# A change to a kernel

A Trainium2 kernel in Tile for eight cores. Each change is traced through the code before it is run; then its result is given, and at the end why.

## The inputs

From the reference program:

~~~python
D_MODEL = 1024
BATCH = 1
SEQ = 512
DEPTH = 2
HEAD_DIM = 64
EPS = 1e-6
NEG_INF = -1e30
GRID_W = 64
A_HEADS = 8
A_KV_HEADS = 2
A_GROUP = A_HEADS // A_KV_HEADS
Q_BLOCK = 128
ROPE_THETA = 10000.0
B_GROUPS = 3
B_HEADS_PER_GROUP = 4
B_HEADS = B_GROUPS * B_HEADS_PER_GROUP
B_WINDOWS = (128, 512, 2048)
B_DILATIONS = (1, 4, 16)
N_BUCKETS = 32
MAX_DISTANCE = 1024
C_HEADS = 8
C_HEAD_DIM = 64
C_INNER = C_HEADS * C_HEAD_DIM
C_GROUPS = 2
C_STATE = 128
C_CONV = 5
C_CHUNK = 128
A_Q = A_HEADS * HEAD_DIM
A_KV = A_KV_HEADS * HEAD_DIM
A_OUT = A_Q
B_QKV = B_HEADS * HEAD_DIM
B_OUT = B_HEADS_PER_GROUP * HEAD_DIM
C_BC = C_GROUPS * C_STATE
C_XBC = C_INNER + 2 * C_BC
N_BRANCH = 3
SPLIT_WIDTHS = (A_Q, A_KV, A_KV, A_OUT,
                B_QKV, B_QKV, B_QKV, B_OUT,
                C_INNER, C_INNER, C_BC, C_BC, C_HEADS, C_HEADS,
                N_BRANCH * D_MODEL)
D_IN_PROJ = sum(SPLIT_WIDTHS)
kernel_name = "hybrid_gated_parallel_encoder"
~~~

The reference program's inputs, by name, type and shape, before any split over the cores:

~~~text
x: bfloat16 [1, 512, 1024]
c: bfloat16 [1, 1024]
norm_w: bfloat16 [2, 1024]
w_ada: bfloat16 [2, 1024, 3072]
b_ada: bfloat16 [2, 3072]
w_in: bfloat16 [2, 1024, 8464]
b_gate: bfloat16 [2, 3072]
q_norm_a: bfloat16 [2, 64]
k_norm_a: bfloat16 [2, 64]
q_norm_b: bfloat16 [2, 64]
k_norm_b: bfloat16 [2, 64]
rel_bias: bfloat16 [32, 12]
conv_w: bfloat16 [2, 5, 1024]
conv_b: bfloat16 [2, 1024]
a_log: bfloat16 [2, 2, 8]
dt_bias: bfloat16 [2, 2, 8]
d_skip: bfloat16 [2, 8]
ssm_norm_w: bfloat16 [2, 512]
w_proj_a: bfloat16 [2, 512, 1024]
w_proj_b: bfloat16 [2, 256, 1024]
w_proj_c: bfloat16 [2, 512, 1024]
w_out: bfloat16 [2, 1024, 1024]
~~~

## The kernel

This version passes the check below. Parts that the changes do not touch are left out, as marked.

~~~python
import math
import contextlib
import numpy as np
import ml_dtypes
from concourse import mybir, bass
BF = mybir.dt.bfloat16
FH = mybir.dt.float16
F32 = mybir.dt.float32
I32 = mybir.dt.int32
AF = mybir.ActivationFunctionType
ALU = mybir.AluOpType
AX = mybir.AxisListType
# ... lines 13 to 33 left out
def _consts():
# ... lines 35 to 57 left out
    for half, pos in ((0, t // 64), (1, t % 64)):
        ang = pos.astype(np.float32)[:, None] * freqs
        for pair in range(2):
            sl = slice(half * 32 + pair * 16, half * 32 + pair * 16 + 16)
# ... lines 62 to 73 left out
def kernel(tc, ins, outs):
    nc = tc.nc
    V, S, G, T = nc.vector, nc.scalar, nc.gpsimd, nc.tensor
    consts = {k: nc.inline_tensor(v, name="cst_" + k) for k, v in _consts().items()}
    win = ins["w_in"]
    out = outs[0]
    with contextlib.ExitStack() as st:
        PC = st.enter_context(tc.sbuf_pool(name="const", bufs=1))
        PW = st.enter_context(tc.sbuf_pool(name="wts", bufs=1))
        PB = st.enter_context(tc.sbuf_pool(name="work", bufs=1))
        PB2 = st.enter_context(tc.sbuf_pool(name="work2", bufs=2))
        PS = st.enter_context(tc.psum_pool(name="ps", bufs=1))
# ... lines 86 to 88 left out
        def pt(shape=(128, 512), dt=F32):
            return PS.tile(list(shape), dt, name="pt", tag="pt", bufs=2)
# ... lines 91 to 94 left out
        modg = [PC.tile([128, 8, 3], F32, name=f"modg{l}") for l in range(2)]
        halls = [PB.tile([128, 8, 512], FH, name=f"hall{l}") for l in range(2)]
# ... lines 97 to 102 left out
                                             sems=len(allbufs) + 10))
        stc.enter_context(tc.manual_schedule())
        semi = iter(cc.sems)
        def xchg(dst, src, **kw):
            sem = next(semi)
            inc = cc.remote_dma_broadcast_einops(dst, src, remote_sem=sem, **kw)
            cc.wait_inc(sem, inc, acquire=[dst])
        prmc = PC.tile([8, 128], BF, name="prmc")
        masks = PC.tile([128, 512], BF, name="masks")
        mge, mle, ident, flip = (masks[:, i * 128:(i + 1) * 128] for i in range(4))
        xin = PB.tile([64, 1024], BF, name="xin", tag="g3")
        wada = [PB.tile([128, 8, 384], BF, name=f"wada{l}", tag=f"t{l}") for l in range(2)]
        nc.sync.dma_start(out=masks[:], in_=consts["masks"][:, :])
        nc.sync.dma_start(out=xin[:], in_=ins["x"][0])
        nc.sync.dma_start(out=prmc[:], in_=ins["c"].rearrange("a (k f) -> (a k) f", f=128))
        for kh in range(2):
            nc.sync.dma_start(out=wada[0][:, kh * 4:kh * 4 + 4, :],
                              in_=ins["w_ada"][0, kh * 512:kh * 512 + 512, :].rearrange("(k p) n -> p k n", p=128))
        S.preload_act_table_set("natural_log_exp_and_others")
        prma = PC.tile([22, 128], BF, name="prma")
        G.dma_start(out=prma[0:16, :], in_=ins["norm_w"].rearrange("l (k f) -> (l k) f", f=128))
        G.dma_start(out=prma[16:22, :], in_=ins["b_ada"].rearrange("l (k f) -> (l k) f", f=128))
        epst = PC.tile([128, 2], F32, name="epst")
        V.memset(epst[:, 0:1], EPS)
        V.memset(epst[:, 1:2], 4 * EPS)
        nhalf = PC.tile([128, 5], F32, name="nhalf")
        V.memset(nhalf[:], -0.5)
        onesb = PC.tile([128, 128], BF, name="onesb")
        V.memset(onesb[:], 1.0)
# ... lines 132 to 138 stand in the diff
        ones2 = PC.tile([2, 512], F32, name="ones2")
        V.memset(ones2[:], 1.0)
        xpad = PB.tile([128, 516], BF, name="xpad")
        V.memset(xpad[:, 0:2], 0.0)
        V.memset(xpad[:, 514:516], 0.0)
        yB = PB.tile([64, 512], BF, name="yB")
        V.memset(yB[:], 0.0)
        pid = nc.sync.partition_id()
        c64 = pid * 64
        g64 = (pid & 4) * 16
        h64 = (pid & 6) * 32
        vpid = V.partition_id()
        vj = vpid & 1
        vj2 = vj * 2
        vg = vpid // 4
        spid = S.partition_id()
        gpid = G.partition_id()
        gj = gpid & 1
        S.dma_start(out=row[0:1, 0:4], in_=ins["a_log"].rearrange("l d h -> h (l d)")[bass.ds(spid, 1), :])
        S.dma_start(out=row[0:1, 4:8], in_=ins["dt_bias"].rearrange("l d h -> h (l d)")[bass.ds(spid, 1), :])
        cw = ins["conv_w"].rearrange("l d f -> (l d) f")
        G.dma_start(out=row[0:1, 138:266], in_=ins["k_norm_a"].rearrange("l f -> (l f)")[None, :])
        G.dma_start(
            out=tabs[0:32, :],
            in_=ins["rel_bias"].rearrange("b (g h) -> b g h", g=3)[:, :, bass.ds(gpid // 2, 1)].rearrange("b g h -> b (g h)"),
        )
        G.dma_start(out=prm[6:16, 0:64], in_=cw[:, bass.ds(gpid * 64, 64)])
        G.dma_start(out=prm[6:16, 64:128].rearrange("r (j x) -> r j x", x=16),
                    in_=cw[:, 512:1024].rearrange("r (j x) -> r j x", x=128)[:, :, bass.ds(gpid * 16, 16)])
        G.dma_start(out=cbr[:, 0:64], in_=ins["conv_b"][:, bass.ds(gpid * 64, 64)])
        G.dma_start(out=cbr[:, 64:128].rearrange("r (j x) -> r j x", x=16),
                    in_=ins["conv_b"][:, 512:1024].rearrange("r (j x) -> r j x", x=128)[:, :, bass.ds(gpid * 16, 16)])
        def small_params():
            S.dma_start(out=row[0:1, 8:10], in_=ins["d_skip"].rearrange("l h -> h l")[bass.ds(spid, 1), :])
            S.dma_start(out=row[0:1, 10:138], in_=ins["q_norm_a"].rearrange("l f -> (l f)")[None, :])
            S.dma_start(out=prm[0:6, :], in_=ins["b_gate"].rearrange("l (k f) -> (l k) f", f=128))
        def more_params():
            for l in range(2):
                G.dma_start(
# ... lines 178 to 185 stand in the diff
        def seg(dst, l, off, n):
            nc.sync.dma_start(out=dst, in_=win[l, :, bass.ds(off, n)].rearrange("(k p) n -> p k n", p=128))
        def load_w1(l, part):
            w1 = W[l]["w1"]
            if part == 0:
                seg(w1[:, :, 0:64], l, c64, 64)
                seg(w1[:, :, 64:128], l, g64 + 512, 64)
                seg(w1[:, :, 128:192], l, h64 + 2048, 64)
                seg(w1[:, :, 192:256], l, g64 + 640, 64)
            else:
                seg(W[l]["w1b"][:, :, 0:64], l, h64 + 2816, 64)
                nc.sync.dma_start(
                    out=W[l]["wd"][:], in_=win[l, :, 5376:5392].rearrange("(k p) n -> p k n", p=128))
        def pick_wd(l):
            V.tensor_copy(W[l]["w1b"][:, :, 64:66].rearrange("p k (d h) -> p k d h", h=1),
                          W[l]["wd"][:].rearrange("p k (d h) -> p k d h", d=2)[:, :, :, bass.ds(vpid, 1)])
        def load_wf(l):
            wf = W[l]["wf"]
            seg(wf[:, :, 0:64], l, c64 + 3840, 64)
            for j in range(4):
                seg(wf[:, :, 64 + 16 * j:80 + 16 * j], l, pid * 16 + (4864 + 128 * j), 16)
        def load_wf2(l):
            wf = W[l]["wf"]
            seg(wf[:, :, 128:192], l, c64 + 768, 64)
            seg(wf[:, :, 192:256], l, c64 + 4352, 64)
        def load_w2(l):
            w2 = W[l]["w2"]
            for g in range(3):
                seg(w2[:, :, g * 64:g * 64 + 64], l, h64 + (1280 + 256 * g), 64)
# ... lines 215 to 224 left out
        def load_proj(l, part, src):
            wp, wo = W[l]["wp"], W[l]["wo"]
            if part < 2:
# ... lines 228 to 230 left out
                for j in range(4):
                    nc.sync.dma_start(out=wp[:, o + j, :],
                                      in_=ins[name][l].rearrange("(r j p) n -> j r p n", j=4, p=16)[j])
            elif part == 2:
                gate(wp[:, 4, 0:1], src)
                for q in range(8):
                    nc.sync.dma_start(
                        out=wp[q * 16:q * 16 + 16, 4:8, :],
                        in_=ins["w_proj_b"][l, (q // 2) * 64:(q // 2) * 64 + 64, :].rearrange("(j p) n -> p j n", p=16))
            else:
                gate(wo[0:1, :, 0], src)
                for k in range(0, 8, 2):
                    nc.sync.dma_start(
                        out=wo[:, k:k + 2, :],
                        in_=ins["w_out"][l, k * 128:(k + 2) * 128, :].rearrange("(k p) n -> p k n", p=128))
        cth = PC.tile([128, 8], F32, name="cth")
        cact = PC.tile([128, 8], BF, name="cact")
        prmA = PC.tile([128, 22], F32, name="prmA")
        nw = prmA[:, 0:16].rearrange("p (l k) -> p l k", l=2)
        s1 = PC.tile([128, 2, 8], F32, name="s1")
        hgate = PC.tile([128, 2, 8], F32, name="hgate")
# ... lines 252 to 258 left out
        def mod_send(l, pm):
            mods = PC.tile([128, 3], F32, name=f"mods{l}")
            V.scalar_tensor_tensor(out=mods[:], in0=pm[:, 0:3], scalar=1.0,
                                   in1=prmA[:, 16 + 3 * l:19 + 3 * l], op0=ALU.mult, op1=ALU.add)
# ... lines 263 to 266 left out
        def mod_done(l):
            m = mod_of(l)
            V.scalar_tensor_tensor(out=s1[:, l, :], in0=m[:, 8:16], scalar=1.0, in1=nw[:, l, :], op0=ALU.add, op1=ALU.mult)
# ... lines 270 to 278 left out
        def warm(n):
            ps = acc()
            for i in range(n):
                T.matmul(ps[:], lhsT=ident, rhs=masks[:], start=(i == 0), stop=(i == n - 1))
        def row_rms(l, sq=None):
# ... lines 284 to 286 left out
            pr = pt((128, 64))
# ... lines 288 to 290 left out
            S.activation(out=rs[:], in_=pr[:], func=AF.Ln, scale=1.0 / 1024, bias=epst[:, 0:1])
            S.activation(out=rs[:], in_=rs[:], func=AF.Exp, scale=-0.5)
            return rs
        def send_h(l, make):
            h = PB.tile([128, 8, 64], FH, name="hloc")
            for ks in (slice(0, 2), slice(2, 4), slice(4, 8)):
# ... lines 297 to 299 left out
        pT = pt((128, 80), BF)
        T.transpose(pT[:, 0:8], prmc[:], ident[0:8, 0:8])
        S.activation(out=cth[:], in_=pT[:, 0:8], func=AF.Exp, scale=-1.0)
        V.tensor_scalar(out=cth[:], in0=cth[:], scalar1=1.0, scalar2=None, op0=ALU.add)
        V.reciprocal(out=cth[:], in_=cth[:])
        V.tensor_tensor(out=cact[:], in0=cth[:], in1=pT[:, 0:8], op=ALU.mult)
        pX = mm((128, 8, 64), BF)
        for k in range(8):
            T.transpose(pX[:, k, :], xin[:, k * 128:(k + 1) * 128], ident[0:64, 0:64])
        sq0 = PB.tile([128, 8, 64], BF, name="sqx")
        S.activation(out=sq0[:], in_=pX[:], func=AF.Square)
# ... lines 311 to 316 left out
        pT1 = pt((128, 80), BF)
        T.transpose(pT1[:, 0:22], prma[:], ident[0:22, 0:22])
        V.tensor_copy(prmA[:], pT1[:, 0:22])
        pm = mod_matmul(0)
        h0 = PB.tile([128, 8, 64], FH, name="hloc")
# ... lines 322 to 324 left out
        pieces = (slice(0, 2), slice(2, 4), slice(4, 8))
# ... lines 326 to 335 left out
        more_params()
        warm(7)
        gate(W[0]["wf"][0:1, 0, 0:256:16], h0[0:1, 7, 0:1])
        gate(W[0]["w2"][0:1, 0, 0:512:64], h0[0:1, 7, 0:1])
        gate(W[0]["wm"][0:1, 0, 0:1], h0[0:1, 7, 0:1])
        load_wf(0)
        nc.sync.dma_start(out=onehot[:], in_=consts["onehot"][:, :])
        nc.sync.dma_start(out=ropec[:], in_=consts["rope"][:, :])
        load_wf2(0)
        load_w2(0)
        load_wm(0)
        identf = PC.tile([128, 128], F32, name="identf")
        V.tensor_copy(identf[:], ident)
        identh = PC.tile([128, 128], FH, name="identh")
        V.tensor_copy(identh[:], ident)
        selr = PC.tile([2, 2, 512], BF, name="selr")
        for l in range(2):
            V.tensor_copy(selr[:, l, :], ident[0:2, l:l + 1].to_broadcast([2, 512]))
        mod_done(0)
        m0 = mod_of(0)
        def modulate(ks):
            for k in range(ks.start, ks.stop):
                V.tensor_scalar(out=halls[0][:, k, :], in0=halls[0][:, k, :], scalar1=s1[:, 0, k:k + 1],
                                scalar2=m0[:, k:k + 1], op0=ALU.mult, op1=ALU.add)
        modulate(pieces[0])
        modulate(pieces[1])
        modulate(pieces[2])
        pick_wd(0)
# ... lines 364 to 371 stand in the diff
            pb = acc((128, 266))
            T.matmul(pb[:], lhsT=onesb[0:1, 0:128], rhs=row[:], start=True, stop=True)
            S.copy(out=rowb[:], in_=pb[:])
            S.activation(out=aneg[:], in_=rowb[:, 0:4].rearrange("p (l d) -> p l d", l=2), func=AF.Exp)
            V.tensor_scalar(out=aneg[:], in0=aneg[:], scalar1=-1.0, scalar2=None, op0=ALU.mult)
            for l in range(2):
                V.tensor_scalar(out=dskd[:, l, :], in0=ident[0:64, 0:64], scalar1=rowb[0:64, 8 + l:9 + l], scalar2=0.5,
                                op0=ALU.mult, op1=ALU.mult)
# ... lines 380 to 390 stand in the diff
                i = 6 + 5 * l + d
                V.tensor_scalar(out=cdiag[:, l, d, :], in0=ident, scalar1=prmT[:, i:i + 1], scalar2=None, op0=ALU.mult)
        rct = PC.tile([128, 2, 4, 2, 64], FH, name="rct")
        rst = PC.tile([128, 2, 4, 2, 64], FH, name="rst")
        cosv = ropec[:, 0:256].rearrange("p (t f) -> p t f", t=4)
        sinv = ropec[:, 256:512].rearrange("p (t f) -> p t f", t=4)
        def make_rope(l):
            for q in range(2):
                w = rowb[:, 10 + 128 * q + 64 * l:74 + 128 * q + 64 * l]
                ws = PB2.tile([128, 64], F32, name="ws")
                V.tensor_scalar(out=ws[:], in0=w, scalar1=(0.125 if q == 0 else 1.0), scalar2=None, op0=ALU.mult)
                G.tensor_tensor(out=rct[:, l, :, q, :], in0=cosv, in1=ws[:].unsqueeze(1).to_broadcast([128, 4, 64]), op=ALU.mult)
                wp_ = PB2.tile([128, 64], F32, name="wp_")
                for pr_ in range(2):
                    V.tensor_copy(wp_[:].rearrange("p (h a f) -> p h a f", h=2, a=2)[:, :, pr_, :],
                                  ws[:].rearrange("p (h a f) -> p h a f", h=2, a=2)[:, :, 1 - pr_, :])
                G.tensor_tensor(out=rst[:, l, :, q, :], in0=sinv, in1=wp_[:].unsqueeze(1).to_broadcast([128, 4, 64]), op=ALU.mult)
        bias = PC.tile([128, 2, 768], BF, name="biast")
        bw = PC.tile([128, 516], BF, name="bw")
        def bias_vectors():
            pvs = []
            for i in range(3):
                pv = (sc, pt, pt)[i]()
                o = i * 512
                if i < 2:
                    T.matmul(pv[0:1, :], lhsT=tabs[:, 0:1], rhs=onehot[:, o:o + 512], start=True, stop=True)
                else:
                    for g in range(2):
# ... lines 419 to 422 left out
        vsb = PC.tile([1, 1536], BF, name="vsb")
        def copy_bias(i):
            S.copy(out=vsb[:, i * 512:i * 512 + 512], in_=pvs[i][0:1, :])
        def make_bias():
# ... lines 427 to 430 left out
            for e in range(2):
                for g in range(2):
                    src = vdr[0:1, 1024 + 256 * g:1280 + 256 * g]
                    nc.sync.dma_start(out=bias[:, e, 512 + 128 * g:640 + 128 * g],
                                      in_=bass.AP(src.tensor, src.offset, [[1, 128], [1, 128]]))
        nc.sync.dma_start(out=wada[1][:], in_=ins["w_ada"][1].rearrange("(k p) n -> p k n", p=128))
        def send_out(q):
            po = pt((64, 256))
            for k in range(2):
                T.transpose(po[:, k * 128:(k + 1) * 128], xT[:, q * 2 + k, :], identf[:])
            S.copy(out=xo[:, q, :], in_=po[:])
            xchg(xall[q], xo[:, q, :], repeat="R p f -> S p R f")
        xo = PB.tile([64, 4, 256], BF, name="xo", tag="xo")
        h0v = halls[0][0:64].bitcast(BF).rearrange("p (q r) f -> p q (r f)", q=2)
        xall = [h0v[:, q].rearrange("p (r f) -> p r f", r=8) for q in range(2)]
        xall += [b_[0:64].rearrange("p j t -> p (j t)").rearrange("p (r f) -> p r f", r=8) for b_ in bcgs]
        for l in range(2):
            w1, w2, wf, wm = (W[l][k] for k in ("w1", "w2", "wf", "wm"))
            hall, bcg, gg = halls[l], bcgs[l], ggs[l]
            yag, ybg, ycg = ygs[l]
            alloc_proj(l)
            wp, wo = W[l]["wp"], W[l]["wo"]
            hB = PB.tile([128, 8, 128, 2], FH, name="hB", tag="t0")
            hv = hall[:].bitcast(I32)
            for kh in range(2):
                G.tensor_copy(
                    hB[:].rearrange("p k m o -> p k (m o)").bitcast(I32)[:, kh * 4:kh * 4 + 4, :],
                    hv[:, kh * 4:kh * 4 + 4, bass.ds(gj, 128, step=2)])
            qk = PB.tile([128, 4, 3, 64], FH, name="qk")
            vt = PB.tile([128, 4, 128], BF, name="vt")
            xdt = PB.tile([128, 4, 2], F32, name="xdt")
            qr = PB.tile([128, 4, 2, 64], FH, name="qr")
            rt = PB.tile([128, 4, 2, 64], FH, name="rt")
            def rope(t0):
                V.tensor_tensor(out=qr[:, t0:t0 + 2], in0=qk[:, t0:t0 + 2, 0:2, :], in1=rct[:, l, t0:t0 + 2], op=ALU.mult)
                for pr_ in range(2):
                    for q in range(2):
                        V.tensor_tensor(
                            out=rt[:, t0:t0 + 2, q, :].rearrange("p t (h a f) -> p t h a f", h=2, a=2)[:, :, :, pr_, :],
# ... lines 470 to 476 stand in the diff
                for k in range(8):
                    T.matmul(ps[:], lhsT=wsl[:, k, :], rhs=hall[:, k, :], start=(k == 0), stop=(k == 7))
                return ps
            s3 = sc()
            pst.append(s3[:, 0:322])
            def projA(t, ks):
                for k in ks:
                    T.matmul(pst[t][:, 0:256], lhsT=hall[:, k, t * 128:(t + 1) * 128], rhs=w1[:, k, :],
                             start=(k == 0), stop=(k == 7))
            def projA2(t):
                for k in range(8):
                    T.matmul(pst[t][:, 256:322], lhsT=hall[:, k, t * 128:(t + 1) * 128], rhs=W[l]["w1b"][:, k, :],
                             start=(k == 0), stop=(k == 7))
            for k0 in (0, 2):
                for t in range(4):
                    projA(t, range(k0, k0 + 2))
            sqp, rsp = [], []
            def squares(t):
                if t % 2 == 0:
                    sqp.append(PB2.tile([128, 2, 3, 64], F32, name="sqa"))
                S.activation(out=sqp[t // 2][:, t % 2], in_=pst[t][:, 0:192].rearrange("p (a f) -> p a f", a=3), func=AF.Square)
            def rstd(p):
                ssq = PB2.tile([128, 2, 3], F32, name="ssqa")
                V.tensor_reduce(out=ssq[:], in_=sqp[p][:], axis=AX.X, op=ALU.add)
                rs = PB2.tile([128, 2, 3], F32, name="rsa")
                S.activation(out=rs[:], in_=ssq[:], func=AF.Ln, scale=1.0 / 64, bias=epst[:, 0:1])
                S.activation(out=rs[:], in_=rs[:], func=AF.Exp, scale=-0.5)
                rsp.append(rs)
            def step(t):
                V.tensor_tensor(
                    out=xdt[:, t, :],
                    in0=pst[t][:, 320:322],
                    in1=rowb[:, 4 + 2 * l:6 + 2 * l], op=ALU.add)
            def norm(t):
                V.tensor_tensor(out=qk[:, t], in0=pst[t][:, 0:192].rearrange("p (a f) -> p a f", a=3),
                                in1=rsp[t // 2][:, t % 2].unsqueeze(2).to_broadcast([128, 3, 64]), op=ALU.mult)
            def values(t):
                S.copy(out=vt[:, t, :], in_=pst[t][:, 192:320])
# ... lines 515 to 538 left out
            step(2)
            step(3)
            if l == 0:
                make_cdiag(0)
                copy_bias(1)
            psf = fm(wf[:, :, 0:128], acc)
            S.copy(out=xpad[:, 2:514], in_=psf[:])
            for t in range(2, 4):
                norm(t)
                values(t)
            if l == 0:
                copy_bias(2)
            ab = PB.tile([128, 4, 2], F32, name="ab")
            V.scalar_tensor_tensor(out=ab[:], in0=xdt[:], scalar=-1.0, in1=xdt[:], op0=ALU.mult, op1=ALU.max)
            S.activation(out=ab[:], in_=ab[:], func=AF.Exp, scale=-1.0)
            S.activation(out=ab[:], in_=ab[:], func=AF.Ln, bias=1.0)
            rope(0)
            rope(2)
            S.preload_act_table_set("exp_and_others")
            if l == 0:
                copy_bias(0)
                make_bias()
            dt = PB.tile([128, 4, 2], F32, name="dt")
            V.scalar_tensor_tensor(out=dt[:], in0=xdt[:], scalar=0.0, in1=ab[:], op0=ALU.max, op1=ALU.add)
            aa = PB.tile([128, 4, 2], F32, name="aa")
            V.tensor_tensor(out=aa[:], in0=dt[:], in1=aneg[:, l:l + 1, :].to_broadcast([128, 4, 2]), op=ALU.mult)
            psg = fm(wf[:, :, 128:256])
            psx = mm()
            T.matmul(psx[:], lhsT=cbr[:], rhs=selr[:, l, :], start=True, stop=False)
# ... lines 568 to 578 stand in the diff
            tg = PB.tile([128, 512], BF, name="tg")
            S.activation(out=tg[:], in_=psg[:], func=AF.Tanh, scale=0.5)
            tt = PB.tile([128, 512], BF, name="convt")
# ... lines 582 to 598 stand in the diff
                    self.ps = ps = mm((128, 512))
                    for k in range(8):
                        T.matmul(ps[:], lhsT=hB[:, k, :, e], rhs=w2[:, k, :], start=(k == 0), stop=(k == 7))
                def stats(self):
                    ps = self.ps
                    sq = PB2.tile([128, 5, 64], F32, name="sqb")
                    S.activation(out=sq[:], in_=ps[:, 0:320].rearrange("p (a f) -> p a f", a=5), func=AF.Square, scale=0.125)
                    tb = PB2.tile([128, 64], BF, name="tgb")
                    S.activation(out=tb[:], in_=ps[:, 448:512], func=AF.Tanh, scale=0.5)
                    S.copy(out=vB[:, self.e], in_=ps[:, 320:448].rearrange("p (a f) -> p a f", a=2))
                    ssq = PB2.tile([128, 5], F32, name="ssqb")
                    V.tensor_reduce(out=ssq[:], in_=sq[:], axis=AX.X, op=ALU.add)
# ... lines 611 to 619 stand in the diff
                def __init__(self, widths, vblks):
                    self.widths, self.vblks = widths, vblks
                    self.s, self.P, self.pp, self.PT = [], [], [], []
                    self.n = len(widths)
                def vmax(self):
                    self.nm = PB2.tile([128, 1], F32, name="nm")
                    if self.n == 1:
                        V.tensor_reduce(out=self.nm[:], in_=self.s[0], axis=AX.X, op=ALU.max, negate=True)
                        return
                    m2 = PB2.tile([128, 2], F32, name="nm2")
                    for i, s_ in enumerate(self.s):
                        V.tensor_reduce(out=m2[:, i:i + 1], in_=s_, axis=AX.X, op=ALU.max, negate=True)
                    V.tensor_reduce(out=self.nm[:], in_=m2[:], axis=AX.X, op=ALU.min)
                def exp(self):
                    self.den = PB2.tile([128, self.n], F32, name=f"den{self.n}")
                    for i, w in enumerate(self.widths):
                        P = PB2.tile([128, w], BF, name=f"P{w}")
                        S.activation(out=P[:], in_=self.s[i], func=AF.Exp, bias=self.nm[:], accum_out=self.den[:, i:i + 1])
                        self.P.append(P)
                def diag(self):
                    rd = PB2.tile([128, 1], F32, name="rd")
                    if self.n == 2:
                        ds_ = PB2.tile([128, 1], F32, name="dsum")
                        V.tensor_tensor(out=ds_[:], in0=self.den[:, 0:1], in1=self.den[:, 1:2], op=ALU.add)
                        V.reciprocal(out=rd[:], in_=ds_[:])
                    else:
                        V.reciprocal(out=rd[:], in_=self.den[:])
                    self.dg = PB2.tile([128, 128], BF, name="dg")
                    V.tensor_scalar(out=self.dg[:], in0=ident, scalar1=rd[:], scalar2=None, op0=ALU.mult)
                def tp(self):
                    for i, w in enumerate(self.widths):
                        pp = pt()
                        for b in range(w // 128):
                            T.matmul(pp[:, b * 128:(b + 1) * 128], lhsT=self.P[i][:, b * 128:(b + 1) * 128],
                                     rhs=self.dg[:], start=True, stop=True)
                        self.pp.append(pp)
                def cp(self):
                    for i, w in enumerate(self.widths):
                        PT = PB2.tile([128, w], BF, name=f"PT{w}")
                        S.copy(out=PT[:], in_=self.pp[i][:, 0:w])
                        self.PT.append(PT)
                def pv(self, py):
                    blks = [PT[:, b * 128:(b + 1) * 128] for PT, w in zip(self.PT, self.widths) for b in range(w // 128)]
                    for b, blk in enumerate(blks):
                        T.matmul(py, lhsT=self.vblks[b], rhs=blk, start=(b == 0), stop=(b == len(blks) - 1))
# ... lines 665 to 671 stand in the diff
                A[t].pv(py[:])
                V.scalar_tensor_tensor(out=yA[:, t * 128:(t + 1) * 128], in0=py[:], scalar=0.5,
                                       in1=sgz[0:64, t * 128:(t + 1) * 128], op0=ALU.mult, op1=ALU.mult)
            gt = PB.tile([128, 3, 512], BF, name="gt", tag="gt")
            gps = {}
            def filler():
                for j in range(3):
                    gps[j] = ps = acc()
                    for k in range(8):
                        T.matmul(ps[:], lhsT=wm[:, k, j * 128:(j + 1) * 128], rhs=hall[:, k, :], start=(k == 0), stop=(k == 7))
                        yield
            fl = filler()
            def fill(n):
                for _ in range(n):
                    next(fl)
            def gate_tanh(j):
                S.activation(out=gt[:, j, :], in_=gps[j][:], func=AF.Tanh, scale=0.5, bias=bgh[:, 3 * l + j:3 * l + j + 1])
            E = PB.tile([128, 2560], BF, name="E", tag="t1")
            def decays(i):
                if i < 3:
                    S.activation(out=E[:, i * 512 + (i + 1) * 128:(i + 1) * 512], in_=crf[:, (i + 1) * 128:],
                                 func=AF.Exp, bias=ncf[:, i:i + 1], scale=-1.0)
                if i > 0:
                    S.activation(out=E[:, i * 512:i * 512 + i * 128], in_=crb[:, 0:i * 128],
                                 func=AF.Exp, bias=cbx[:, i:i + 1])
            Ms = {}
            def ssd_m(i):
                ps = mm()
                T.matmul(ps[:], lhsT=bc2[:, 0, i * 128:(i + 1) * 128], rhs=bc2[:, 1, :], start=True, stop=True)
                M = PB.tile([128, 512], BF, name="M", bufs=3)
                V.tensor_tensor(out=M[:], in0=ps[:], in1=E[:, i * 512:(i + 1) * 512], op=ALU.mult)
                Ms[i] = M
            def ssd_y(i):
                M = Ms[i]
                d0, d1 = i * 128, (i + 1) * 128
                if i > 0:
                    T.matmul(pyc[:, 0:d0], lhsT=xb[:, i, :], rhs=M[:, 0:d0], start=False, stop=False)
                if i < 3:
                    T.matmul(pyc[:, d1:512], lhsT=xf[:, i, :], rhs=M[:, d1:512], start=False, stop=False)
                T.matmul(pyc[:, d0:d1], lhsT=xt[:, i, :], rhs=M[:, d0:d1], start=False, stop=(i == 3))
# ... lines 712 to 731 stand in the diff
                for ct in cts:
                    for j in range(4):
                        T.matmul(pp[:, ct, :], lhsT=wp[:, 4 * b + j, ct * 128:(ct + 1) * 128], rhs=yg[:, j, :],
                                 start=(j == 0), stop=(j == 3))
                return pp
            pb0 = ProjB(0)
            scoreA(0)
            scoreA(1)
            csr = PB.tile([2, 512], F32, name="csr", tag="g2")
            V.tensor_tensor_scan(out=csr[:], data0=ones2[:], data1=pa[:], initial=0.0, op0=ALU.mult, op1=ALU.add)
            A[0].vmax()
            cs2 = PB.tile([2, 512], F32, name="cs2")
            V.scalar_tensor_tensor(out=cs2[:], in0=pa[:], scalar=identf[0:2, 1:2], in1=csr[:], op0=ALU.mult, op1=ALU.subtract)
            crf = PB.tile([128, 512], F32, name="crf", tag="crf")
            crb = PB.tile([128, 512], F32, name="crb")
            G.dma_start(out=crf[:], in_=cs2[0:1, :].unsqueeze(1).to_broadcast([1, 128, 512]))
            G.dma_start(out=crb[:], in_=cs2[1:2, :].unsqueeze(1).to_broadcast([1, 128, 512]))
            A[1].vmax()
            pb0.stats()
            A[0].exp()
            A[1].exp()
            pb1 = ProjB(1)
            fill(3)
            A[0].diag()
            A[0].tp()
            A[1].diag()
            A[0].cp()
            load_proj(l, 2, A[0].dg[:, 0:1])
            pb0.norm()
            pb1.stats()
            pct = pt((128, 4, 2))
# ... lines 763 to 781 left out
            ed = PB.tile([128, 4, 128], BF, name="ed")
            ds1 = PB.tile([128, 4, 128], BF, name="ds1")
            ds2 = PB.tile([128, 4, 128], BF, name="ds2")
            G.tensor_tensor(out=td[:], in0=ncf[:].unsqueeze(2).to_broadcast([128, 4, 128]),
                            in1=crf[:].rearrange("p (i l) -> p i l", i=4), op=ALU.subtract)
            G.tensor_tensor(out=td2[:], in0=crb[:].rearrange("p (i l) -> p i l", i=4),
                            in1=cbx[:].unsqueeze(2).to_broadcast([128, 4, 128]), op=ALU.add)
            G.tensor_tensor(out=ds1[:], in0=mge.unsqueeze(1).to_broadcast([128, 4, 128]),
                            in1=dt[:, :, 0].unsqueeze(2).to_broadcast([128, 4, 128]), op=ALU.mult)
            G.tensor_tensor(out=ds2[:], in0=mle.unsqueeze(1).to_broadcast([128, 4, 128]),
                            in1=dt[:, :, 1].unsqueeze(2).to_broadcast([128, 4, 128]), op=ALU.mult)
            G.tensor_tensor(out=ds1[:], in0=ds1[:], in1=ds2[:], op=ALU.add)
            sz = PB.tile([64, 512], BF, name="sz")
            G.tensor_copy(sz[:], sgz[64:128, :])
            for j in range(4):
                G.tensor_scalar(out=wp[:, 8 + j, :], in0=wp[:, 8 + j, :], scalar1=prmT[:, 16 + 4 * l + j:17 + 4 * l + j],
                                scalar2=None, op0=ALU.mult)
            if l == 0:
                mod_send(1, mod_matmul(1))
            fill(2)
            outA(1)
            decays(0)
            A[2].diag()
            A[3].diag()
            xt = PB.tile([128, 4, 64], BF, name="xt")
            xf = PB.tile([128, 4, 64], BF, name="xf")
            xb = PB.tile([128, 4, 64], BF, name="xb")
            px = mm((128, 4, 64), BF)
            for u in range(4):
# ... lines 811 to 831 stand in the diff
            V.tensor_tensor(out=xf[:], in0=px[:], in1=dt8[:, :, 0].unsqueeze(2).to_broadcast([128, 4, 64]), op=ALU.mult)
# ... lines 833 to 849 stand in the diff
                for e in range(2):
                    V.tensor_copy(bias[:, e, 0:512], bw[:, bass.ds(3 - e - vj2, 512)])
            fill(4)
            scoreB(0)
            B[0].vmax()
            outA(3)
            xchg(yag[:], yA[:], rearrange="R (j p) (S t) -> S (R p) j t", sizes={"p": 16, "t": 64})
            if l == 0:
                W[1]["w1b"] = PW.tile([128, 8, 66], BF, name="w1b")
                W[1]["wd"] = PW.tile([128, 8, 16], BF, name="wd")
                W[1]["w1"] = PW.tile([128, 8, 256], BF, name="w1")
            B[0].exp()
            bc2 = PB.tile([128, 2, 512], BF, name="bc2")
            V.tensor_copy(bc2[:], bcg[:].rearrange("p (c g) t -> p c g t", g=2)[:, :, bass.ds(vg, 1), :]
                          .rearrange("p c g t -> p c (g t)"))
            V.tensor_tensor(out=E[:].rearrange("p (i x) -> p i x", x=640)[:, :, 0:128], in0=ed[:], in1=ds1[:], op=ALU.mult)
            fill(4)
            B[0].diag()
            gate_tanh(1)
            xchg(gg[:, :, 0:2, :], gt[:, 0:2, :], rearrange="R p j (S t) -> S p R j t", sizes={"t": 64})
            ssd_m(0)
            scoreB(1)
            B[0].tp()
            B[0].cp()
            B[1].vmax()
            B[1].exp()
            fill(4)
            ssd_m(1)
            decays(2)
# ... lines 879 to 913 left out
            V.scalar_tensor_tensor(out=mrg[0][:], in0=gv[:, 0:8, :], scalar=1.0, in1=ppa[:], op0=ALU.add, op1=ALU.mult)
# ... lines 915 to 919 left out
            rsch = PB.tile([128, 64], FH, name="rsch")
            gc = PB.tile([128, 8, 64], BF, name="gc")
            def half(b, hf):
# ... lines 923 to 928 left out
                ks = slice(hf * 4, hf * 4 + 4)
                V.scalar_tensor_tensor(out=(mrg[1] if b == 1 else gc)[:, ks], in0=gv[:, b * 8 + hf * 4:b * 8 + 4 + hf * 4, :],
                                       scalar=1.0, in1=pp[:], op0=ALU.add, op1=ALU.mult)
            def total(hf, first, last):
                ks = slice(hf * 4, hf * 4 + 4)
                for b in (first, last):
# ... lines 935 to 937 left out
                    V.tensor_tensor(out=(mac if b == first else mg_)[:, ks], in0=(mrg[0] if b == first else mac)[:, ks],
                                    in1=mrg[b][:, ks], op=ALU.add)
            half(1, 0)
            half(2, 0)
            pr = pt((128, 64))
            for j in range(4):
                T.matmul(pr[:], lhsT=onesb[:, 0:128], rhs=sqc[:, j, :], start=(j == 0), stop=(j == 3))
            S.activation(out=rsc[:], in_=pr[:], func=AF.Ln, scale=1.0 / 512, bias=epst[:, 1:2])
# ... lines 946 to 963 left out
            for q in range(4):
                ks = slice(q * 2, q * 2 + 2)
                V.tensor_tensor(out=go[:, ks], in0=po[q], in1=hgate[:, l, ks].unsqueeze(2).to_broadcast([128, 2, 64]), op=ALU.mult)
                (G if l == 0 and q < 2 else V).tensor_tensor(out=xT[:, ks], in0=xT[:, ks], in1=go[:, ks], op=ALU.add)
# ... lines 968 to 971 left out
            if l == 0:
# ... lines 973 to 976 left out
                def make1(h, ks):
                    n = ks.stop - ks.start
                    V.tensor_tensor(out=h[:, ks], in0=xs[:, ks], in1=rs[:].unsqueeze(1).to_broadcast([128, n, 64]), op=ALU.mult)
                    V.tensor_tensor(out=h[:, ks], in0=h[:, ks],
                                    in1=mod_of(1)[:, ks].unsqueeze(2).to_broadcast([128, n, 64]), op=ALU.add)
# ... lines 982 to 995 left out
~~~

## The check

Each version is built for the chip and then run in the instruction-level simulator with its race detector on. The run must end, and the outputs must be finite and agree with the reference within bounds. A version can fail by a data race, a semaphore race, a deadlock, NaN or inf, wrong values, a read of memory that it has not written, or a refusal by the build. The simulator fills memory that was never written with NaN and refuses most reads of bytes that still belong to an earlier tile. Tile gives a tile its slot at its first write; tiles of one tag take their slots in the order in which the code first writes them, while other ready work may be reordered; a deadlock over slots is found when the kernel is built. The race detector takes semaphore waits and drains, with what follows from them, as order. Queue order serves between TensorE's matmuls and transposes, except in the row-tile case below; on another engine it does not order a compute instruction's write after an earlier compute instruction's read, whatever the distance. It also counts as data races, when nothing orders them, two engines on one PSUM bank and 32-partition quadrant, reads included; two matmuls from different row tiles of one tiling mode into one bank and quadrant; and two Pool instructions in which different Q7 cores both read or both write the same 16 partitions, the cores being counted from each operand's start partition. A wait on an engine's compute instruction covers its earlier compute instructions. Most reads of SBUF or PSUM bytes last written under another tensor's name are refused, padding included.

## Change 1, to the kernel above

~~~diff
--- before.py
+++ after.py
@@ -132,7 +132,7 @@
         PRMB = 24
         prm = PC.tile([PRMB, 128], BF, name="prm")
         cbr = PC.tile([2, 128], BF, name="cbr")
-        prmn = PC.tile([4, 64], BF, name="prmn")
+        prmn = PC.tile([4, 128], BF, name="prmn")
         row = PC.tile([1, 266], BF, name="rowp")
         tabs = PC.tile([33, 3], BF, name="tabs")
         V.memset(tabs[:], -1e30)
@@ -178,8 +178,8 @@
                     out=prm[16 + 4 * l:20 + 4 * l, :].rearrange("j (r p) -> j r p", p=16),
                     in_=ins["ssm_norm_w"][l].rearrange("(r j p) -> j r p", j=4, p=16),
                 )
-            G.dma_start(out=prmn[0:2, :], in_=ins["q_norm_b"][:, :])
-            G.dma_start(out=prmn[2:4, :], in_=ins["k_norm_b"][:, :])
+            G.dma_start(out=prmn[0:2, 0:64], in_=ins["q_norm_b"][:, :])
+            G.dma_start(out=prmn[2:4, 0:64], in_=ins["k_norm_b"][:, :])
         W = [dict(), dict()]
         def gate(dst, src):
             V.tensor_copy(dst, src.to_broadcast(list(dst.shape)))
@@ -364,8 +364,10 @@
         prmT = PC.tile([128, PRMB], F32, name="prmT")
         rowb = PC.tile([128, 266], F32, name="rowb")
         bgh = PC.tile([128, 6], F32, name="bgh")
-        wnb = PC.tile([64, 4], F32, name="wnb")
-        wqkb = PC.tile([64, 2], F32, name="wqkb")
+        wnb = PC.tile([128, 4], F32, name="wnb")
+        wqkb = PC.tile([128, 2], F32, name="wqkb")
+        wkk = PC.tile([128, 2], F32, name="wkk")
+        V.memset(wkk[0:64], 1.0)
         aneg = PC.tile([128, 2, 2], F32, name="aneg")
         dskd = PC.tile([64, 2, 64], BF, name="dskd")
         def make_rows():
@@ -380,11 +382,13 @@
         def make_params():
             pT2 = pt((128, 80), BF)
             T.transpose(pT2[:, 0:PRMB], prm[:], ident[0:PRMB, 0:PRMB])
-            T.transpose(pT2[0:64, PRMB:PRMB + 4], prmn[:], ident[0:4, 0:4])
+            V.tensor_copy(prmn[:, 64:128], prmn[:, 0:64])
+            T.transpose(pT2[:, PRMB:PRMB + 4], prmn[:], ident[0:4, 0:4])
             V.tensor_copy(prmT[:], pT2[:, 0:PRMB])
             V.tensor_scalar(out=bgh[:], in0=prmT[:, 0:6], scalar1=0.5, scalar2=None, op0=ALU.mult)
-            V.tensor_copy(wnb[:], pT2[0:64, PRMB:PRMB + 4])
+            V.tensor_copy(wnb[:], pT2[:, PRMB:PRMB + 4])
             V.scalar_tensor_tensor(out=wqkb[:], in0=wnb[:, 0:2], scalar=0.125, in1=wnb[:, 2:4], op0=ALU.mult, op1=ALU.mult)
+            V.tensor_copy(wkk[64:128], wqkb[64:128])
         cdiag = PC.tile([128, 2, 5, 128], BF, name="cdiag")
         def make_cdiag(l):
             for d in range(5):
@@ -470,7 +474,7 @@
                             in0=qk[:, t0:t0 + 2, q, :].rearrange("p t (h a f) -> p t h a f", h=2, a=2)[:, :, :, 1 - pr_, :],
                             in1=rst[:, l, t0:t0 + 2, q, :].rearrange("p t (h a f) -> p t h a f", h=2, a=2)[:, :, :, pr_, :],
                             op=ALU.mult)
-                V.tensor_tensor(out=qr[:, t0:t0 + 2], in0=qr[:, t0:t0 + 2], in1=rt[:, t0:t0 + 2], op=ALU.add)
+                V.tensor_tensor(out=qk[:, t0:t0 + 2, 0:2, :], in0=qr[:, t0:t0 + 2], in1=rt[:, t0:t0 + 2], op=ALU.add)
             pst = [mm((128, 322))[:] for t in range(3)]
             def fm(wsl, tag=mm):
                 ps = tag()
@@ -568,11 +572,12 @@
             for d in range(5):
                 T.matmul(psx[:], lhsT=cdiag[:, l, d, :], rhs=xpad[:, d:d + 512], start=False, stop=(d == 4))
             qaT = PB.tile([64, 512], FH, name="qaT")
-            kaT = PB.tile([64, 512], FH, name="kaT")
-            pq = pt((64, 2, 512), FH)
+            kkT = PB.tile([128, 512], FH, name="kkT")
+            kaT, kb0T = kkT[0:64, :], kkT[64:128, :]
+            pq = pt((128, 2, 512), FH)
             for t in range(4):
-                for q in (1, 0):
-                    T.transpose(pq[:, q, t * 128:(t + 1) * 128], qr[:, t, q, :], identh[:])
+                T.transpose(pq[:, 1, t * 128:(t + 1) * 128], qk[:, t, 1:3, :].rearrange("p a f -> p (a f)"), identh[:])
+                T.transpose(pq[0:64, 0, t * 128:(t + 1) * 128], qk[:, t, 0, :], identh[:])
             pa = pt((2, 512))
             for t in range(4):
                 T.transpose(pa[:, t * 128:(t + 1) * 128], aa[:, t, :], identf[:])
@@ -582,17 +587,16 @@
             S.activation(out=tt[:], in_=psx[:], func=AF.Tanh, scale=0.5)
             sgz = PB.tile([128, 512], BF, name="sgz")
             V.scalar_tensor_tensor(out=sgz[:], in0=tg[:], scalar=1.0, in1=psg[:], op0=ALU.add, op1=ALU.mult)
-            V.tensor_copy(kaT[:], pq[:, 1, :])
-            S.copy(out=qaT[:], in_=pq[:, 0, :])
+            V.tensor_scalar(out=kkT[:], in0=pq[:, 1, :], scalar1=wkk[:, l:l + 1], scalar2=None, op0=ALU.mult)
+            S.copy(out=qaT[:], in_=pq[0:64, 0, :])
             xb2 = PB.tile([128, 512], BF, name="xb2")
             V.scalar_tensor_tensor(out=xb2[:], in0=tt[:], scalar=1.0, in1=psx[:], op0=ALU.add, op1=ALU.mult)
             x2 = xb2[0:64, :]
             xchg(bcg[:], xb2[64:128, :], repeat="R (j p) t -> S (R p) j t", sizes={"p": 16})
             load_proj(l, 0, xb2[0:1, 0:1])
             load_proj(l, 1, xb2[0:1, 0:1])
-            qkB = PB.tile([128, 2, 5, 64], FH, name="qkB")
+            gqk = PB.tile([128, 2, 6, 64], FH, name="gqk")
             vB = PB.tile([128, 2, 2, 64], BF, name="vB")
-            sgt = PB.tile([128, 2, 64], FH, name="sgt")
             class ProjB:
                 def __init__(self, e):
                     self.e = e
@@ -611,9 +615,9 @@
                     self.rs = PB2.tile([128, 5], F32, name="rsb")
                     G.tensor_scalar(out=ssq[:], in0=ssq[:], scalar1=EPS, scalar2=None, op0=ALU.add)
                     G.tensor_tensor(out=self.rs[:], in0=ssq[:], in1=nhalf[:], op=ALU.pow)
-                    V.scalar_tensor_tensor(out=sgt[:, self.e], in0=tb[:], scalar=1.0, in1=ps[:, 448:512], op0=ALU.add, op1=ALU.mult)
+                    V.scalar_tensor_tensor(out=gqk[:, self.e, 0, :], in0=tb[:], scalar=1.0, in1=ps[:, 448:512], op0=ALU.add, op1=ALU.mult)
                 def norm(self):
-                    V.tensor_tensor(out=qkB[:, self.e], in0=self.ps[:, 0:320].rearrange("p (a f) -> p a f", a=5),
+                    V.tensor_tensor(out=gqk[:, self.e, 1:6, :], in0=self.ps[:, 0:320].rearrange("p (a f) -> p a f", a=5),
                                     in1=self.rs[:].unsqueeze(2).to_broadcast([128, 5, 64]), op=ALU.mult)
             yA = PB.tile([64, 512], BF, name="yA")
             class Att:
@@ -665,7 +669,7 @@
             A = [Att([512], [vt[:, b, 0:64] for b in range(4)]) for t in range(4)]
             def scoreA(t):
                 s_ = sc()
-                T.matmul(s_[:], lhsT=qaT[:, t * 128:(t + 1) * 128], rhs=kaT[:], start=True, stop=True)
+                T.matmul(s_[:], lhsT=qaT[:, t * 128:(t + 1) * 128], rhs=kaT, start=True, stop=True)
                 A[t].s = [s_[:]]
             def outA(t):
                 py = mm((64, 128))
@@ -712,20 +716,21 @@
             B = [Att([512, 256], [vt[:, b, 64:128] for b in range(4)] + [vB[:, e, 0, :], vB[:, e, 1, :]]) for e in range(2)]
             def scoreB(e):
                 s1_ = sc()
-                T.matmul(s1_[:], lhsT=qb0T[:, e * 128:(e + 1) * 128], rhs=kb0T[:], start=True, stop=False)
+                T.matmul(s1_[:], lhsT=gqT[64:128, e * 128:(e + 1) * 128], rhs=kb0T, start=True, stop=False)
                 T.matmul(s1_[:], lhsT=flip, rhs=bias[:, e, 0:512], start=False, stop=True)
                 s2_ = sc()
                 for g in range(2):
-                    i = g * 256 + e * 128
                     o = g * 128
-                    T.matmul(s2_[:, o:o + 128], lhsT=qb12T[:, i:i + 128], rhs=kb12T[:, i:i + 128], start=True, stop=False)
+                    ps_ = slice(g * 64, g * 64 + 64)
+                    es = slice(e * 128, e * 128 + 128)
+                    T.matmul(s2_[:, o:o + 128], lhsT=gqT[ps_, 256 + e * 128:384 + e * 128], rhs=k12T[ps_, es], start=True, stop=False)
                     T.matmul(s2_[:, o:o + 128], lhsT=flip, rhs=bias[:, e, 512 + o:640 + o], start=False, stop=True)
                 B[e].s = [s1_[:], s2_[:, 0:256]]
             def outB(e):
                 py = mm((64, 128))
                 B[e].pv(py[:])
                 V.scalar_tensor_tensor(out=yB[:, bass.ds(vj2 + e, 128, step=4)], in0=py[:], scalar=0.5,
-                                       in1=sgb[:, e * 128:(e + 1) * 128], op0=ALU.mult, op1=ALU.mult)
+                                       in1=gqT[0:64, e * 128:(e + 1) * 128], op0=ALU.mult, op1=ALU.mult)
             def merge(b, yg, pp=None, cts=range(8)):
                 if pp is None:
                     pp = mm((128, 8, 64))
@@ -811,21 +816,17 @@
                 T.transpose(px[:, u, :], x2[:, u * 128:(u + 1) * 128], ident[0:64, 0:64])
             dt8 = PB.tile([128, 4, 2], F32, name="dt8")
             V.tensor_scalar(out=dt8[:], in0=dt[:], scalar1=0.125, scalar2=None, op0=ALU.mult)
-            kb0T = PB.tile([64, 512], FH, name="kb0T")
-            qg = PB.tile([64, 512], FH, name="qg")
-            qb0T, sgb = qg[:, 0:256], qg[:, 256:512]
-            kb12T = PB.tile([64, 512], FH, name="kb12T")
-            qb12T = PB.tile([64, 512], FH, name="qb12T")
-            pq = pt((64, 1024), FH)
-            for u in range(4):
-                T.transpose(pq[:, u * 128:(u + 1) * 128], qk[:, u, 2, :], identh[:])
-            for e in range(2):
-                T.transpose(pq[:, 512 + e * 128:640 + e * 128], qkB[:, e, 0, :], identh[:])
-                T.transpose(pq[:, 768 + e * 128:896 + e * 128], sgt[:, e, :], identh[:])
-            V.tensor_scalar(out=kb0T[:], in0=pq[:, 0:512], scalar1=wqkb[:, l:l + 1], scalar2=None, op0=ALU.mult)
+            gqT = PB.tile([128, 512], FH, name="gqT")
+            k12T = PB.tile([128, 256], FH, name="k12T")
+            pq = pt((128, 768), FH)
+            for a in range(3):
+                for e in range(2):
+                    T.transpose(pq[:, a * 256 + e * 128:a * 256 + e * 128 + 128],
+                                gqk[:, e, 2 * a:2 * a + 2, :].rearrange("p a f -> p (a f)"), identh[:])
+            V.tensor_scalar(out=k12T[:], in0=pq[:, 512:768], scalar1=wqkb[:, l:l + 1], scalar2=None, op0=ALU.mult)
             A[2].tp()
             A[2].cp()
-            S.copy(out=qg[:], in_=pq[:, 512:1024])
+            S.copy(out=gqT[:], in_=pq[:, 0:512])
             load_proj(l, 3, A[2].dg[0:1, 0:1])
             fill(2)
             gate_tanh(0)
@@ -833,17 +834,9 @@
             V.tensor_tensor(out=xb[:], in0=px[:], in1=dt8[:, :, 1].unsqueeze(2).to_broadcast([128, 4, 64]), op=ALU.mult)
             S.copy(out=xt[:], in_=px[:])
             V.tensor_tensor(out=td[:], in0=td[:], in1=td2[:], op=ALU.min)
-            pq = pt((64, 1024), FH)
-            for g in range(2):
-                for e in range(2):
-                    o = g * 256 + e * 128
-                    T.transpose(pq[:, o:o + 128], qkB[:, e, 3 + g, :], identh[:])
-                    T.transpose(pq[:, 512 + o:640 + o], qkB[:, e, 1 + g, :], identh[:])
-            V.tensor_scalar(out=kb12T[:], in0=pq[:, 0:512], scalar1=wqkb[:, l:l + 1], scalar2=None, op0=ALU.mult)
             outA(2)
             A[3].tp()
             A[3].cp()
-            S.copy(out=qb12T[:], in_=pq[:, 512:1024])
             decays(1)
             S.activation(out=ed[:], in_=td[:], func=AF.Exp)
             if l == 0:
~~~

### Trace

1. The hunks, in order.
 - `prmn` grows to [4,128]; its two DMAs fill columns 0:64.
 - `wnb` and `wqkb` take 128 partitions. `wkk` [128,2] F32 is new, with rows 0:64 set to 1.0.
 - `make_params` copies `prmn` into columns 64:128, transposes to 128 partitions of `pT2`, and fills `wkk[64:128]`.
 - `rope` ends by writing `qk[:, .., 0:2, :]` instead of `qr`.
 - `kkT` [128,512] replaces `kaT` and `kb0T`; the first `pq` (tag `pt`) becomes (128,2,512) FH.
 - `gqk` [128,2,6,64] replaces `qkB` and `sgt`.
 - `scoreA`, `scoreB` and `outB` read the new names. `scoreB` now uses partitions 64:128 for some operands.
 - One `pq` (128,768) FH with six transposes replaces two tiles of (64,1024); `gqT` and `k12T` are new.

2. Parameters: is every byte of `prmn` written before the transpose? Rows 0:2 and 2:4 of columns 0:64 come from the two DMAs, and `V.tensor_copy(prmn[:, 64:128], prmn[:, 0:64])` writes the rest. The transpose has K=4 and output [128,4] at columns 24:28 of `pT2`. That is an even count from an even start, so the 2-byte pairs are aligned words. `wnb` holds q_norm for l=0,1 in columns 0:2 and k_norm in 2:4, repeated on both partition halves. `wqkb` is therefore 0.125·q·k on all 128 rows.

3. `wkk`: rows 0:64 come from the memset and 64:128 from `wqkb[64:128]`, with source and destination both at partition 64. Its first read is `kkT`, earlier than the old read of `wqkb`. The call of `make_params` is on an unprinted line, but the printed `make_cdiag(0)`, which reads `prmT`, stands before `kkT`, and `prmT` is written only in `make_params`. That body is traced whole, so `wkk` precedes `kkT` too.

4. `rope` in place: can the add overwrite `qk` while an earlier multiply still reads it? For t0=0, one V multiply reads `qk[:,0:2,0:2]` into `qr`, four read it into `rt`, and then the add reads `qr` and `rt` and writes `qk`. The add has a read-after-write on the last `rt` multiply. A wait on that instruction covers the earlier V ones, so all reads of `qk` are over. Index 2 is untouched. `norm(2)` and `norm(3)` stand before both calls, so no late norm overwrites a rotated value.

5. First `pq`: 2·512·2 = 2048 bytes, one bank. For t=0..3, `qk[:, t, 1:3, :]` flattens to 128 columns, giving rows 0:64 = rotated kA and 64:128 = kB0. The q transpose fills only `pq[0:64, 0]`, and S copies exactly those 64 partitions, so nothing unwritten is read. V reads `pq[:,1,:]` in the same bank as S. Both accesses belong to one tile, and Tile serializes a same-bank pair of two engines within a tensor. `kkT` rows are kA·1 and kB0·0.125·q·k, as wanted. All operands of the transposes are FH.

6. `gqk`: w2 columns 0:320 are q0,q1,q2,k1,k2, since the removed code used index 0 for q0, `1 + g` for q and `3 + g` for k. With the gate at index 0, the order is gate,q0,q1,q2,k1,k2.
 - a=0 gives gate on rows 0:64 and q0 on 64:128, columns 0:256.
 - a=1 gives q1 and q2, columns 256:512.
 - a=2 gives k1 and k2, columns 512:768.
 The tile takes 1536 bytes, within a bank. The removed first group already read both e of `qkB` and `sgt` here, and `norm` writes all five indices in one instruction, so the earlier reading of k1 and k2 finds data. `k12T` scales both halves by the doubled `wqkb`.

7. `scoreB` indices, e=1: s1 takes `gqT[64:128, 128:256]` = q0 and `kkT[64:128, :]`; both start at 64. For s2, g=0 takes rows 0:64, `gqT` columns 384:512 and `k12T` 128:256; g=1 takes rows 64:128 of the same columns. These are q(1+g) and k(1+g) of the right e. `outB` reads `gqT[0:64, 128:256]`, the gate, starting at partition 0 like its other operands.

8. Row tiles: does s2 now place two row tiles of one mode in one bank? For g=0 the product uses array rows 0:64, and for g=1 rows 64:128; both outputs cover all four quadrants of `s2_`. The Trainium skill's PSUM page warns that two such writes collide or give wrong sums. The issued sequence is row tile 0 (K=64), `flip` (K=128, full array), row tile 64 (K=64), `flip` (K=128). No two half-height products are adjacent. The full-height product is a different tiling mode and uses both row halves, so queue order serves from the first product to it and from it to the third. By that chain the two half tiles are ordered. The skill's TensorE page also states that matmuls start and complete in program order. It does not say in so many words that a full-height matmul between two row tiles separates them, so some doubt stays here.

9. The other row-tile meetings: s1 has one product at rows 64:128 followed by a full `flip`. `scoreA` uses rows 0:64 in other `sc` tiles, and a slot is taken over only after its readers have finished, which orders PE through another engine. The g=1 `start=True` clears bits of the bank, but the g=0 group has ended by then, so its data stays.

10. `pt` slots, two of them: after the change the order is `pq`, A[2]'s `pp`, A[3]'s `pp`. A[3]'s `pp` needs either `pq` released by V `k12T` and S `gqT`, or A[2]'s `pp` released by `A[2].cp`. S issues `A[2].cp` and then the `gqT` copy; `A[2].cp` needs only PE's `A[2].tp`, issued before `outA(2)` and `A[3].tp`. No wait points backwards. The removed tile took one V and one S read with it, and their results now come from the first tile.

11. Lifetimes and space: `kkT` lives until `scoreB(1)`; layer 1's write must wait for those PE reads, all earlier on the queue. SBUF shrinks: `kb0T`, `qg`, `kb12T` and `qb12T` (4 KiB) give way to `gqT` and `k12T` (1.5 KiB), while `gqk` equals `qkB` plus `sgt` at 1536 bytes. Pool receives no new operand. V's new PSUM reads have one tensor input plus a pointer scalar, which is legal.

12. Weighing: indices, scales and first writes agree, and no wait cycle appears. The riskiest new access is the g=1 product in `s2_` from rows 64:128 after the g=0 product from rows 0:64 in the same bank. The line that closes it is the full-height `T.matmul(s2_[:, o:o + 128], lhsT=flip, ...)` between them. The likely outcome is a pass; a PSUM data race at that place is the main alternative.

Verdict before the run: it passes the check (chance of passing: 66 in 100).

### Result

The version failed with a data race.

~~~text
concourse.bass_interp.WorkerRaceCondition: Worker process crashed during simulation: 1 (exit code 1), 2 (exit code 1), 3 (exit code 1), 4 (exit code 1), 5 (exit code 1), 6 (exit code 1), 7 (exit code 1), 8 (exit code 1)
Worker 1 raised bass_rust.PsumBankConflict: PSUM bank conflict (core 0): PE WRITE(sc_854) and the earlier PE WRITE(sc_854) both use PSUM bank 7, partitions 0-31, and nothing orders them: the earlier instruction is PE instruction #508 and engine PE is only synchronized with PE instructions through #486. PSUM collision: two Tensor Engine matmuls from different row tiles (stationary operands at SBUF partitions 0 and 64, tiling mode 64x128) write the same PSUM bank quadrant (partitions 0-127 and 0-127) without ordering. The PE array runs different row tiles of one tiling mode concurrently; on trn2 [cut]
Prior Instruction I-855 :  PE Matmult out=[dt.float32@sc_854_set:[[512, 128], [1, 128]]] in=[dt.float16@k12T_799_set:[[256, 64], [1, 128]], dt.float16@gqT_798_set+256:[[512, 64], [1, 128]]] start_tensor_calc=True stop_tensor_calc=False tile_size=(64, 128) tile_position=(0, 0) ldweights=False  layer=timed_kernel
Current Instruction I-857 :  PE Matmult out=[dt.float32@sc_854_set+128:[[512, 128], [1, 128]]] in=[dt.float16@k12T_799_set+16384:[[256, 64], [1, 128]], dt.float16@gqT_798_set+33024:[[512, 64], [1, 128]]] start_tensor_calc=True stop_tensor_calc=False tile_size=(64, 128) tile_position=(64, 0) ldweights=False  update:S[PE_88]+=3 layer=timed_kernel
Prior Instruction Traceback:
File "kernel.py", line 846, in kernel
scoreB(0)
File "kernel.py", line 726, in scoreB
T.matmul(s2_[:, o:o + 128], lhsT=gqT[ps_, 256 + e * 128:384 + e * 128], rhs=k12T[ps_, es], start=True, stop=False)
~~~

## Trying a fix

On core 0, I-857 and the prior I-855 both write `sc_854` in bank 7, as tiling mode 64x128 at rows 64 and 0. PE is synchronized with itself only through #486, before #508; the rest of the reason is cut. They are the g=1 and g=0 products of `s2_` in `scoreB(0)`. The diff's `ps_` slice put them there; both formerly started at partition 0. The full-height `flip` product between them adds no wait, so step 8's chain fails. Equal row tiles or separate banks would serve. Full height needs no further bank: both stacked queries meet a key block whose other half is zero. The same loop serves e=1. `s1_` has one half-height product, and its slot changes hands only after its readers.

~~~diff
--- before.py
+++ after.py
@@ -369,4 +369,7 @@
         wkk = PC.tile([128, 2], F32, name="wkk")
         V.memset(wkk[0:64], 1.0)
+        k12T = PC.tile([128, 2, 256], FH, name="k12T")
+        V.memset(k12T[64:128, 0, :], 0.0)
+        V.memset(k12T[0:64, 1, :], 0.0)
         aneg = PC.tile([128, 2, 2], F32, name="aneg")
         dskd = PC.tile([64, 2, 64], BF, name="dskd")
@@ -722,7 +725,6 @@
                 for g in range(2):
                     o = g * 128
-                    ps_ = slice(g * 64, g * 64 + 64)
                     es = slice(e * 128, e * 128 + 128)
-                    T.matmul(s2_[:, o:o + 128], lhsT=gqT[ps_, 256 + e * 128:384 + e * 128], rhs=k12T[ps_, es], start=True, stop=False)
+                    T.matmul(s2_[:, o:o + 128], lhsT=gqT[:, 256 + e * 128:384 + e * 128], rhs=k12T[:, g, es], start=True, stop=False)
                     T.matmul(s2_[:, o:o + 128], lhsT=flip, rhs=bias[:, e, 512 + o:640 + o], start=False, stop=True)
                 B[e].s = [s1_[:], s2_[:, 0:256]]
@@ -818,5 +820,4 @@
             V.tensor_scalar(out=dt8[:], in0=dt[:], scalar1=0.125, scalar2=None, op0=ALU.mult)
             gqT = PB.tile([128, 512], FH, name="gqT")
-            k12T = PB.tile([128, 256], FH, name="k12T")
             pq = pt((128, 768), FH)
             for a in range(3):
@@ -824,5 +825,7 @@
                     T.transpose(pq[:, a * 256 + e * 128:a * 256 + e * 128 + 128],
                                 gqk[:, e, 2 * a:2 * a + 2, :].rearrange("p a f -> p (a f)"), identh[:])
-            V.tensor_scalar(out=k12T[:], in0=pq[:, 512:768], scalar1=wqkb[:, l:l + 1], scalar2=None, op0=ALU.mult)
+            for g in range(2):
+                gs = slice(g * 64, g * 64 + 64)
+                V.tensor_scalar(out=k12T[gs, g, :], in0=pq[gs, 512:768], scalar1=wqkb[gs, l:l + 1], scalar2=None, op0=ALU.mult)
             A[2].tp()
             A[2].cp()
~~~

Every product into `s2_` now spans all 128 rows, so no two row tiles meet in its bank. The cross terms are finite queries times written zeros, and both layers rewrite only the nonzero halves. `k12T` grows from 512 to 1024 bytes per partition, less than the change saved. The remaining risk is a fault later in the run, in `outB`, in the values or in layer 1, that the early stop hid; the indices traced there agree, so a pass is likely. Chance of passing: 86 in 100.

The patched version passed the check.

The run confirms that the data race is gone and that no later fault shows; the patched version was not run on a chip. The patch cures the fault: both key products now use the full-height row tile, with no added wait. It gives up the two half-height products of `s2_`, and costs 512 more bytes per partition in `k12T`, two memsets in all, and one more V instruction per layer. The stacked transposes stay.

## Why change 1 failed

The check lets queue order serve between TensorE's matmuls and transposes, except across row tiles of one tiling mode that write one bank and quadrant; there a semaphore wait or a drain is needed, and a full-height product issued in between is neither. Before the change `qb12T` and `kb12T` both lay on partitions 0:64, so both products were in one row tile. The Trainium skill's PSUM page gives error 1004 for such a pair at four or more fp32 columns, and here each has 128. Whether the product in between keeps them apart on a chip was not run.

The trace in hindsight. Step 8 went wrong. It asked the right question, found both tiles and the bank, and then closed with "By that chain the two half tiles are ordered". The chain was an assumption: the check printed above grants queue order between TensorE's matmuls and transposes "except in the row-tile case below", and names nothing that an intervening full-height matmul settles. That sufficed to forecast the data race. Step 12 repeated the chain as the closing line, though it kept the race as the main alternative.

Step 8 also leaned on the TensorE page's program order for starts and completions, while the PSUM page warns of collisions between row tiles.

Step 9 said a slot is reused only after its readers finish; that does not help inside one tile. The patched version leaves the half-height product of `s1_` and the slots as they were, and passes.

To carry over. When a change packs two K=64 operands onto partitions 0:64 and 64:128, check whether both products write one PSUM bank and quadrant; a full-height matmul issued between them is not a wait and, by this check, does not order them.
